# Wait placement on the weight-load and attention paths, and the dt transpose rewritten as a matmul

A Trainium2 kernel in raw Bass, reviewed for correctness before it was run.

## The reference

~~~python
import math
import jax, jax.numpy as jnp
from jax import lax
import numpy as np
D_MODEL = 1024
BATCH = 1
SEQ = 1024
DEPTH = 2
D_MIX = D_MODEL
EPS = 1e-5
ATTN_HEADS = 4
ATTN_QK_DIM = 64
ATTN_V_DIM = 2 * ATTN_QK_DIM
ATTN_WIDTH = ATTN_HEADS * ATTN_V_DIM
Q_BLOCK = 128
ROPE_THETA = 500000.0
ROT_DIM = ATTN_QK_DIM // 4
SC_WIDTH = 256
SC_CONV = 3
SSD_HEADS = 4
SSD_HEAD_DIM = 64
SSD_WIDTH = SSD_HEADS * SSD_HEAD_DIM
SSD_GROUPS = 2
SSD_STATE = 128
SSD_HEADS_PER_GROUP = SSD_HEADS // SSD_GROUPS
SSD_CONV = 3
SSD_CHUNK = 128
SSD_XBC = SSD_WIDTH + 2 * SSD_GROUPS * SSD_STATE
D_FF = 2816
FFN_CONV = 3
Q_COLS = ATTN_HEADS * 2 * ATTN_QK_DIM
K_COLS = Q_COLS
V_COLS = ATTN_WIDTH
_SEG = [Q_COLS, K_COLS, V_COLS, SC_WIDTH, SC_WIDTH, SC_WIDTH, SSD_WIDTH, SSD_XBC, SSD_HEADS, SSD_HEADS]
SPLITS = [int(v) for v in np.cumsum(_SEG)[:-1]]
IN_COLS = int(sum(_SEG))
kernel_name = "hymba_style_bidir_diffattn_shortconv_ssd"
F32 = jnp.float32
def rms_norm(x, g):
    xf = x.astype(F32)
    y = xf * lax.rsqrt(jnp.mean(xf * xf, axis=-1, keepdims=True) + EPS)
    return (y * g.astype(F32)).astype(x.dtype)
def conv_centered(t, w, bias=None):
    K = w.shape[0]
    pad = K // 2
    S = t.shape[1]
    tp = jnp.pad(t, ((0, 0), (pad, pad), (0, 0)))
    out = tp[:, 0:S] * w[0]
    for k in range(1, K):
        out = out + tp[:, k:k + S] * w[k]
    if bias is not None:
        out = out + bias
    return out
def partial_rotary(t, cos, sin):
    half = ROT_DIM // 2
    c = cos[:, :, None, None, :].astype(t.dtype)
    s = sin[:, :, None, None, :].astype(t.dtype)
    t1 = t[..., :half]
    t2 = t[..., half:ROT_DIM]
    return jnp.concatenate([t1 * c - t2 * s, t2 * c + t1 * s, t[..., ROT_DIM:]], axis=-1)
def diff_attention(q, k, v, lam, lam_init, subln_g):
    b, S, h, _, d = q.shape
    nq = S // Q_BLOCK
    scale = d ** -0.5
    qb = q.reshape(b, nq, Q_BLOCK, h, 2, d).transpose(1, 0, 2, 3, 4, 5)
    def block(qi):
        s = jnp.einsum('bqhcd,bkhcd->bhcqk', qi, k).astype(F32) * scale
        p = jax.nn.softmax(s, axis=-1)
        w = p[:, :, 0] - lam * p[:, :, 1]
        return jnp.einsum('bhqk,bkhe->bqhe', w.astype(v.dtype), v)
    o = lax.map(block, qb)
    o = o.transpose(1, 0, 2, 3, 4).reshape(b, S, h, ATTN_V_DIM)
    o = rms_norm(o, subln_g) * (1.0 - lam_init)
    return o.reshape(b, S, h * ATTN_V_DIM)
def ssd_scan(x, dt, A, Bm, Cm):
    b, S, h, p = x.shape
    n = Bm.shape[-1]
    c = S // SSD_CHUNK
    L = SSD_CHUNK
    xd = (x * dt[..., None]).reshape(b, c, L, h, p)
    a = (dt * A).reshape(b, c, L, h).transpose(0, 3, 1, 2)
    Bc = Bm.reshape(b, c, L, h, n)
    Cc = Cm.reshape(b, c, L, h, n)
    a_cs = jnp.cumsum(a, axis=-1)
    mask = jnp.tril(jnp.ones((L, L), dtype=bool))
    seg = a_cs[..., :, None] - a_cs[..., None, :]
    Lmat = jnp.where(mask, jnp.exp(jnp.where(mask, seg, 0.0)), 0.0)
    scores = jnp.einsum('bclhn,bcshn->bhcls', Cc, Bc) * Lmat
    y_diag = jnp.einsum('bhcls,bcshp->bclhp', scores, xd)
    decay_states = jnp.exp(a_cs[..., -1:] - a_cs)
    states = jnp.einsum('bclhn,bhcl,bclhp->bchpn', Bc, decay_states, xd)
    chunk_decay = jnp.exp(a_cs[..., -1])
    def step(hstate, inp):
        st, dec = inp
        return hstate * dec[..., None, None] + st, hstate
    h0 = jnp.zeros((b, h, p, n), dtype=states.dtype)
    _, prev = lax.scan(step, h0, (states.transpose(1, 0, 2, 3, 4), chunk_decay.transpose(2, 0, 1)))
    prev = prev.transpose(1, 0, 2, 3, 4)
    y_off = jnp.einsum('bclhn,bchpn,bhcl->bclhp', Cc, prev, jnp.exp(a_cs))
    return (y_diag + y_off).reshape(b, S, h, p)
def ssd_mixer(xbc, z, dt_f, dt_b, conv_w, conv_b, dt_bias, a_log, d_skip, norm_g):
    b, S, _ = xbc.shape
    xbc = jax.nn.silu(conv_centered(xbc, conv_w, conv_b))
    xs, Bm, Cm = jnp.split(xbc, [SSD_WIDTH, SSD_WIDTH + SSD_GROUPS * SSD_STATE], axis=-1)
    xs = xs.reshape(b, S, SSD_HEADS, SSD_HEAD_DIM).astype(F32)
    Bm = jnp.repeat(Bm.reshape(b, S, SSD_GROUPS, SSD_STATE), SSD_HEADS_PER_GROUP, axis=2).astype(F32)
    Cm = jnp.repeat(Cm.reshape(b, S, SSD_GROUPS, SSD_STATE), SSD_HEADS_PER_GROUP, axis=2).astype(F32)
    A = -jnp.exp(a_log.astype(F32))
    dtb = dt_bias.astype(F32)
    dtf = jax.nn.softplus(dt_f.astype(F32) + dtb[0])
    dtr = jax.nn.softplus(dt_b.astype(F32) + dtb[1])
    flip = lambda t: jnp.flip(t, axis=1)
    y_fwd = ssd_scan(xs, dtf, A[0], Bm, Cm)
    y_bwd = flip(ssd_scan(flip(xs), flip(dtr), A[1], flip(Bm), flip(Cm)))
    y = y_fwd + y_bwd + d_skip.astype(F32)[:, None] * xs
    y = y.reshape(b, S, SSD_WIDTH) * jax.nn.silu(z.astype(F32))
    gs = SSD_WIDTH // SSD_GROUPS
    y = rms_norm(y.reshape(b, S, SSD_GROUPS, gs), norm_g.reshape(SSD_GROUPS, gs))
    return y.reshape(b, S, SSD_WIDTH).astype(z.dtype)
def setup_inputs(seed: int = 0) -> dict:
    key = jax.random.key(seed)
    ks = jax.random.split(key, 24)
    nrm = lambda k, shape, s: jax.random.normal(k, shape, dtype=F32) * s
    x = jax.random.normal(ks[0], (BATCH, SEQ, D_MODEL), dtype=F32)
    offs = jax.random.randint(ks[1], (BATCH, 1), 0, 1024, dtype=jnp.int32)
    positions = (jnp.arange(SEQ, dtype=jnp.int32)[None, :] + offs).astype(jnp.int32)
    dt0 = jnp.exp(jax.random.uniform(ks[10], (DEPTH, 2, SSD_HEADS), minval=math.log(1e-3), maxval=math.log(1e-1)))
    return {
        "x": x,
        "positions": positions,
        "norm_mix_g": 1.0 + nrm(ks[2], (DEPTH, D_MODEL), 0.02),
        "w_in": nrm(ks[3], (DEPTH, D_MODEL, IN_COLS), D_MODEL ** -0.5),
        "lam_q1": nrm(ks[4], (DEPTH, ATTN_QK_DIM), 0.1),
        "lam_k1": nrm(ks[5], (DEPTH, ATTN_QK_DIM), 0.1),
        "lam_q2": nrm(ks[6], (DEPTH, ATTN_QK_DIM), 0.1),
        "lam_k2": nrm(ks[7], (DEPTH, ATTN_QK_DIM), 0.1),
        "subln_g": 1.0 + nrm(ks[8], (DEPTH, ATTN_V_DIM), 0.02),
        "sc_conv_w": nrm(ks[9], (DEPTH, SC_CONV, SC_WIDTH), SC_CONV ** -0.5),
        "ssd_conv_w": nrm(ks[11], (DEPTH, SSD_CONV, SSD_XBC), SSD_CONV ** -0.5),
        "ssd_conv_b": nrm(ks[12], (DEPTH, SSD_XBC), 0.02),
        "ssd_dt_bias": dt0 + jnp.log(-jnp.expm1(-dt0)),
        "ssd_a_log": jnp.log(jax.random.uniform(ks[13], (DEPTH, 2, SSD_HEADS), minval=1.0, maxval=16.0)),
        "ssd_d": 1.0 + nrm(ks[14], (DEPTH, SSD_HEADS), 0.02),
        "ssd_norm_g": 1.0 + nrm(ks[15], (DEPTH, SSD_WIDTH), 0.02),
        "w_out": nrm(ks[16], (DEPTH, D_MIX, D_MODEL), D_MIX ** -0.5),
        "norm_ffn_g": 1.0 + nrm(ks[17], (DEPTH, D_MODEL), 0.02),
        "w_up": nrm(ks[18], (DEPTH, D_MODEL, 2 * D_FF), D_MODEL ** -0.5),
        "ffn_conv_w": nrm(ks[19], (DEPTH, FFN_CONV, 2 * D_FF), FFN_CONV ** -0.5),
        "ffn_conv_b": nrm(ks[20], (DEPTH, 2 * D_FF), 0.02),
        "w_down": nrm(ks[21], (DEPTH, D_FF, D_MODEL), D_FF ** -0.5),
        "final_norm_g": 1.0 + nrm(ks[22], (D_MODEL,), 0.02),
    }
def reference(x, positions, norm_mix_g, w_in, lam_q1, lam_k1, lam_q2, lam_k2, subln_g, sc_conv_w,
              ssd_conv_w, ssd_conv_b, ssd_dt_bias, ssd_a_log, ssd_d, ssd_norm_g, w_out,
              norm_ffn_g, w_up, ffn_conv_w, ffn_conv_b, w_down, final_norm_g):
    b, S, _ = x.shape
    inv_freq = ROPE_THETA ** (-jnp.arange(0, ROT_DIM, 2, dtype=F32) / ROT_DIM)
    ang = positions.astype(F32)[..., None] * inv_freq
    cos, sin = jnp.cos(ang), jnp.sin(ang)
    for l in range(DEPTH):
        lam_init = 0.8 - 0.6 * math.exp(-0.3 * l)
        h = rms_norm(x, norm_mix_g[l])
        proj = h @ w_in[l]
        q, k, v, sc_b, sc_c, sc_h, z, xbc, dt_f, dt_b = jnp.split(proj, SPLITS, axis=-1)
        q = partial_rotary(q.reshape(b, S, ATTN_HEADS, 2, ATTN_QK_DIM), cos, sin)
        k = partial_rotary(k.reshape(b, S, ATTN_HEADS, 2, ATTN_QK_DIM), cos, sin)
        v = v.reshape(b, S, ATTN_HEADS, ATTN_V_DIM)
        lam = (jnp.exp(jnp.sum(lam_q1[l].astype(F32) * lam_k1[l].astype(F32)))
               - jnp.exp(jnp.sum(lam_q2[l].astype(F32) * lam_k2[l].astype(F32))) + lam_init)
        y_attn = diff_attention(q, k, v, lam, lam_init, subln_g[l])
        y_conv = sc_b * conv_centered(sc_c * sc_h, sc_conv_w[l])
        y_ssd = ssd_mixer(xbc, z, dt_f, dt_b, ssd_conv_w[l], ssd_conv_b[l], ssd_dt_bias[l],
                          ssd_a_log[l], ssd_d[l], ssd_norm_g[l])
        y = jnp.concatenate([y_attn, y_conv.astype(y_attn.dtype), y_ssd.astype(y_attn.dtype)], axis=-1)
        x = x + (y @ w_out[l]).astype(x.dtype)
        h = rms_norm(x, norm_ffn_g[l])
        u = conv_centered(h @ w_up[l], ffn_conv_w[l], ffn_conv_b[l])
        g, u = jnp.split(u, 2, axis=-1)
        x = x + ((jax.nn.silu(g) * u) @ w_down[l]).astype(x.dtype)
    return rms_norm(x, final_norm_g)
_drawn_inputs = setup_inputs
def setup_inputs(seed=0):
    import zlib
    import numpy as np
    out = dict(_drawn_inputs(seed))
    spreads = {}
    factors = {'subln_g': 4.402,
     'ssd_conv_b': 3.117,
     'ssd_d': 7.633,
     'ssd_norm_g': 4.72,
     'norm_ffn_g': 3.275,
     'ffn_conv_b': 3.188,
     'final_norm_g': 2.827}
    for name, (base, spread) in spreads.items():
        noise = np.random.default_rng([zlib.crc32(name.encode()), seed]).standard_normal(out[name].shape)
        drawn = base * np.exp(spread * noise) if base else spread * noise
        out[name] = __import__('jax').numpy.asarray(drawn.astype(out[name].dtype))
    for name, factor in factors.items():
        out[name] = (out[name] * factor).astype(out[name].dtype)
    return out
~~~

## The kernel before

This version passed the check below.

Parts that the change does not touch are left out, as marked.

~~~python
import math
from contextlib import ExitStack
import numpy as np
import concourse.bass as bass
from concourse import mybir
F32 = mybir.dt.float32
F32R = mybir.dt.float32r
I32 = mybir.dt.int32
ALU = mybir.AluOpType
ACT = mybir.ActivationFunctionType
AX_X = mybir.AxisListType.X
P = 128
HALF = 512
EPS = 1e-5
ROPE_THETA = 500000.0
RING = 6
RAW = 3
LOOKAHEAD = 4
TWO_PI_PARTS = (6.28125, 1.93500518798828125e-3, 3.01991598196e-7)
PI_BELOW = 3.1415925
ROUND = 12582912.0
def build(nc, x, positions, norm_mix_g, w_in, lam_q1, lam_k1, lam_q2, lam_k2, subln_g, sc_conv_w,
          ssd_conv_w, ssd_conv_b, ssd_dt_bias, ssd_a_log, ssd_d, ssd_norm_g, w_out,
          norm_ffn_g, w_up, ffn_conv_w, ffn_conv_b, w_down, final_norm_g, out):
    _, S, D = x.shape
    L = w_in.shape[0]
    KT = D // P
    TB = S // P
    DQK = lam_q1.shape[1]
    DV = subln_g.shape[1]
    HEADS = 4
    ROT = DQK // 4
    R2 = ROT // 2
    HC = 2 * HEADS
    SCW = sc_conv_w.shape[2]
    SCT = SCW // P
    SSDW = ssd_norm_g.shape[1]
    XT = SSDW // P
    XBCT = ssd_conv_w.shape[2] // P
    NH = ssd_d.shape[1]
    FF = w_down.shape[1]
    FT = FF // P
    CH = 2
    NCH = FT // CH
    assert (S, D, DQK, DV, KT, TB, SCT, XT, XBCT, NH) == (1024, 1024, 64, 128, 8, 8, 2, 2, 6, 4)
    assert FT % CH == 0
    COL_Q, COL_K, COL_V, COL_SC = 0, HC * DQK, 2 * HC * DQK, 2 * HC * DQK + HEADS * DV
    COL_Z = COL_SC + 3 * SCW
    COL_XBC = COL_Z + SSDW
    COL_DT = COL_XBC + XBCT * P
    F_TILES = ([("xbc", t, COL_XBC + t * P) for t in range(XBCT)] + [("z", t, COL_Z + t * P) for t in range(XT)]
               + [(kind, t, COL_SC + n * SCW + t * P) for t in range(SCT) for kind, n in (("c", 1), ("h", 2), ("b", 0))])
    GROUPS = [("v", COL_V), ("q", COL_Q), ("k", COL_K)]
    P_DT = 0
    P_F = 4
    P_G = P_F + 2 * len(F_TILES)
    P_OUT = P_G + KT * len(GROUPS)
    P_UP0 = P_OUT + 2 * KT
    UPN = 4 * CH
    DNN = 2 * CH
    P_BODY = P_UP0 + UPN
    P_DN = P_BODY + (NCH - 1) * (UPN + DNN)
    PANELS = P_DN + DNN
    assert PANELS % RING == 0 and PANELS % RAW == 0 and (UPN + DNN) % RING == 0
    C_FW = [k * 2 * FT for k in range(3)]
    C_FB = 6 * FT
    C_G1 = 8 * FT
    C_G2 = C_G1 + KT
    C_XW = C_G2 + KT
    C_XB = C_XW + 3 * XBCT
    C_SW = C_XB + XBCT
    C_NG = C_SW + 3 * SCT
    C_SUB = C_NG + XT
    C_LAM = C_SUB + 1
    C_A = C_LAM + 1
    C_DTB = C_A + 2 * NH
    C_D = C_DTB + 2 * NH
    NPRM = C_D + XT
    INV_FREQ = [float(np.float32(ROPE_THETA) ** np.float32(-2.0 * j / ROT)) for j in range(R2)]
    LAM_INIT = [0.8 - 0.6 * math.exp(-0.3 * l) for l in range(L)]
    with ExitStack() as ctx:
        def sb(name, shape, dt=F32):
            return ctx.enter_context(nc.sbuf_tensor(name, shape, dt))
        def sem(name):
            return ctx.enter_context(nc.semaphore(name))
# ... lines 86 to 111 left out
        KB = 1024
# ... lines 113 to 127 left out
        E = h_at("E", 0, [P, 2, 2, S])
        WT = [h_at(f"WT{i}", (20 + 4 * i) * KB, [P, TB, P]) for i in range(2)]
# ... lines 130 to 138 left out
        W = [a_at(f"W{i}", (40 + 4 * i) * KB, [P, S]) for i in range(2)]
# ... lines 140 to 150 left out
        DW = TB * 2 * NH
        dtb_ = [a_at(f"dt{i}", 72 * KB + i * 4 * DW, [P, TB, 2 * NH]) for i in range(8)]
        DT_EXP, DT, DT_W, DT_DEC, DT_A, DT_CUM = (dtb_[i] for i in (2, 7, 0, 1, 4, 5))
# ... lines 154 to 171 left out
        ps = ctx.enter_context(nc.psum_tensor("ps", [P, 8, HALF], F32))
# ... lines 173 to 179 left out
        class Count:
            def __init__(self, name, n, credit=0):
                self.sem, self.n, self.credit = ctx.enter_context(nc.semaphore(name)), n, credit
# ... lines 183 to 223 left out
        STEP_A = 17
        DV_STEPS = STEP_A + 3
# ... lines 226 to 253 left out
        s_yn = Count("ssd_output_ready", 1)
        s_g = Count("group_bank_ready", (TB - 1) * len(GROUPS))
        s_ge = Count("group_rows_stored", TB * len(GROUPS))
        s_ra = Count("rotary_products", 2 * TB)
        s_rb = Count("rotary_written", 2 * TB)
        s_kh = Count("k_hi_ready", TB)
        s_kl = Count("k_lo_ready", TB)
        s_kt = Count("k_transposed", TB)
        s_ks = Count("k_stack_ready", TB)
        ITS = HEADS * TB
        s_qh = Count("q_hi_split", ITS)
# ... lines 265 to 294 left out
        STEP = UPN + DNN
        def hi_of(act, l, p, i=None, width=HALF):
            at = p if i is None else p + i * STEP
            loads = p // RAW + 1 if i is None else p // RAW + 1 + i * (STEP // RAW)
            act.wait_ge(s_raw[p % RAW], (l * (PANELS // RAW) + loads) * 16)
            wait(act, s_panel, l, at - RING + 1)
            nc.scalar.activation(whi[p % RING][:, 0:width], raw[p % RAW][:, 0:width], ACT.Copy).then_inc(s_hi.sem, 1)
        def lo_of(dve, l, p, i=None, width=HALF):
            at = p if i is None else p + i * STEP
            wait(dve, s_hi, l, at + 1)
            nc.vector.tensor_tensor(wlo[p % RING][:, 0:width], raw[p % RAW][:, 0:width],
                                    whi[p % RING][:, 0:width].bitcast(F32), ALU.subtract).then_inc(s_split.sem, 1)
        def ahead(part_of, eng, l, p, i=None):
            q = p + LOOKAHEAD
            if q < PANELS:
                part_of(eng, l, q, i)
            else:
                part_of(eng, l + 1, q - PANELS, None, width=16)
        def psum_down(n):
# ... lines 314 to 316 left out
        def _(sp):
            n_setup = 0
            def setup(dst, src):
                sp.dma_start(dst, src).then_inc(s_setup, 16)
            sp.dma_start(xin[:, :, :], x[0].rearrange("(t p) d -> p t d", p=P)).then_inc(s_xin, 16)
            for l in range(L):
                a, b, c = stage[l]
                taps = [ffn_conv_w[l, k].rearrange("(t p) -> t p", p=P) for k in range(3)]
                setup(a[0:2 * FT, :], taps[0])
                setup(a[2 * FT:4 * FT, :], taps[1])
                setup(b[0:2 * FT, :], taps[2])
                setup(b[2 * FT:4 * FT, :], ffn_conv_b[l].rearrange("(t p) -> t p", p=P))
                r = 0
                for src in (norm_mix_g[l], norm_ffn_g[l], ssd_conv_w[l].rearrange("k c -> (k c)"), ssd_conv_b[l],
                            sc_conv_w[l].rearrange("k c -> (k c)"), ssd_norm_g[l], subln_g[l]):
                    rows = src.rearrange("(t p) -> t p", p=P)
                    setup(c[r:r + rows.shape[0], :], rows)
                    r += rows.shape[0]
                assert r == C_LAM - C_G1
                for n, v in enumerate((lam_q1, lam_k1, lam_q2, lam_k2)):
                    setup(lamv[:, n, l, :], v[l].partition_broadcast(P))
                setup(prm[:, l, C_A:C_A + 2 * NH], ssd_a_log[l].rearrange("d h -> (d h)").partition_broadcast(P))
                setup(prm[:, l, C_DTB:C_DTB + 2 * NH], ssd_dt_bias[l].rearrange("d h -> (d h)").partition_broadcast(P))
                for h in range(NH):
                    g, hf = h // 2, h % 2
                    setup(prm[64 * hf:64 * hf + 64, l, C_D + g:C_D + g + 1], ssd_d[l, h:h + 1].partition_broadcast(64))
            setup(pos_i[:, :], positions[0].rearrange("(t p) -> t p", p=P))
            w_in_t = w_in.rearrange("l (k p) n -> l p k n", p=P)
            w_out_t = w_out.rearrange("l (k p) n -> l p k n", p=P)
            w_up_t = w_up.rearrange("l (k p) n -> l p k n", p=P)
            def load(l, dst, src, p, i=None):
                wait(sp, s_split, l, (p if i is None else p + i * STEP) - RAW + 1)
                sp.dma_start(dst, src).then_inc(s_raw[p % RAW], 16)
            def one(ap, l):
                return ap[bass.ds(l, 1)].rearrange("l p k n -> (l p) k n")
            def dt_slot(p):
                return raw[p % RAW][:, 0:16].rearrange("p (k n) -> p k n", n=8)
            def tiles_slot(p):
                return raw[p % RAW][:, :].rearrange("p (k c) -> p k c", c=P)
            def load_up(l, q, p, chunk, i=None):
                cols = bass.ds(chunk * (CH * P) + (q // 4) * P + ((q % 4) // 2) * FF, P)
                load(l, tiles_slot(p), one(w_up_t[:, :, 4 * (q % 2):4 * (q % 2) + 4, cols], l), p, i)
            def load_dn(l, q, p, chunk, i=None):
                src = w_down[bass.ds(l, 1), bass.ds(chunk * (CH * P) + (q % CH) * P, P),
                             (q // CH) * HALF:(q // CH + 1) * HALF].rearrange("l p n -> (l p) n")
                load(l, raw[p % RAW][:, :], src, p, i)
            with nc.sync.Fori(0, L) as l:
                for p in range(P_F):
                    load(l, dt_slot(p), one(w_in_t[:, :, 2 * p:2 * p + 2, COL_DT:COL_DT + 8], l), p)
                for n, (_, _, col) in enumerate(F_TILES):
                    for h in range(2):
                        p = P_F + 2 * n + h
                        load(l, tiles_slot(p), one(w_in_t[:, :, 4 * h:4 * h + 4, col:col + P], l), p)
                for n, (_, col) in enumerate(GROUPS):
                    for k in range(KT):
                        p = P_G + KT * n + k
                        load(l, raw[p % RAW][:, :].rearrange("p (k n) -> p k n", k=1),
                             one(w_in_t[:, :, k:k + 1, col:col + HALF], l), p)
                for n in range(KT):
                    for h in range(2):
                        p = P_OUT + 2 * n + h
                        load(l, tiles_slot(p), one(w_out_t[:, :, 4 * h:4 * h + 4, n * P:(n + 1) * P], l), p)
                for q in range(UPN):
                    load_up(l, q, P_UP0 + q, 0)
                with nc.sync.Fori(0, NCH - 1) as i:
                    for q in range(UPN):
                        load_up(l, q, P_BODY + q, i + 1, i)
                    for q in range(DNN):
                        load_dn(l, q, P_BODY + UPN + q, i, i)
                for q in range(DNN):
                    load_dn(l, q, P_DN + q, NCH - 1)
            for p in range(LOOKAHEAD):
                wait(sp, s_split, L, p - RAW + 1)
                sp.dma_start(dt_slot(p), w_in_t[0, :, 2 * p:2 * p + 2, COL_DT:COL_DT + 8]).then_inc(s_raw[p % RAW], 16)
            sp.dma_start(fg_row[:, :], final_norm_g.partition_broadcast(P)).then_inc(s_fg, 16)
            for b in range(TB):
                sp.wait_ge(s_row, b + 1)
                sp.dma_start(out[0, b * P:(b + 1) * P, :], o_row[b % 2][:, :]).then_inc(s_out[b % 2], 16)
            for i in range(2):
                sp.wait_ge(s_out[i], 16 * (TB // 2))
        N_SETUP = 16 * (L * (4 + 7 + 4 + 2 + NH) + 1)
        @block.gpsimd
        def _(pool):
            g = nc.gpsimd
            g.memset(ident[:, :], 0.0).then_inc(s_const, 1)
            g.memset(ones[:, :], 1.0).then_inc(s_const, 1)
            g.memset(capf[:, :], 0.0).then_inc(s_const, 1)
            g.memset(capb[:, :], 0.0).then_inc(s_const, 1)
            g.memset(minus_half[:, :], -0.5).then_inc(s_const, 1)
            pool.wait_ge(s_const, 5)
            g.affine_select(out=ident[:, :], in_=ident[:, :], compare_op=ALU.not_equal, fill=1.0, base=0,
                            pattern=[[-1, P]], channel_multiplier=1).then_inc(s_const, 1)
            for dst, src, fill, sign in ((upto, ones, 0.0, 1), (downto, ones, 0.0, -1),
                                         (capf, capf, -1e30, 1), (capb, capb, -1e30, -1)):
                g.affine_select(out=dst[:, :], in_=src[:, :], compare_op=ALU.is_ge, fill=fill, base=0,
                                pattern=[[sign, P]], channel_multiplier=-sign).then_inc(s_const, 1)
            def power(c_in, c_out, l, k, n):
# ... lines 414 to 431 left out
            with nc.gpsimd.Fori(0, L) as l:
# ... lines 433 to 437 left out
                with nc.gpsimd.Fori(0, HEADS) as hd:
                    for j in range(TB):
                        src = q_tok[:, j, bass.ds(hd * DV, DV)].rearrange("p (c d) -> p c d", d=DQK)
                        wait(pool, s_qh, l, hd * TB + j + 1)
                        g.tensor_tensor(qsp[j % 2][:, :, 1, :, :], src.unsqueeze(2).broadcast_to([P, 2, 2, DQK]),
                                        qsp[j % 2][:, :, 0, :, :].bitcast(F32), ALU.subtract).then_inc(s_ql.sem, 1)
                power(s_oms, s_ors, l, 1, ITS)
# ... lines 445 to 447 left out
        def _(act):
            a = nc.scalar
            def square_tile(l, k):
                if isinstance(k, int) and k % KT >= 2:
                    wait(act, s_acc, l, k - 1)
                a.activation((sq, ht[0])[k % 2][:, :], xT[:, k % KT, :], ACT.Square).then_inc(s_sq.sem, 1)
            def normed_hi(l, n):
                for k in range(KT):
                    wait(act, s_ht, l, n * KT + k + 1)
                    a.activation(ahi[:, k, :], ht[k % 2][:, :], ACT.Copy).then_inc(s_hh.sem, 1)
            def col(c):
                return pc[:, c:c + 1]
            act.sem_inc(s_qs.sem, s_qs.credit)
# ... lines 461 to 481 left out
            with nc.scalar.Fori(0, L) as l:
# ... lines 483 to 485 left out
                wait(act, s_panel, l, P_F)
                a.activation(dtT[:, :], pair(2)[0:8, :], ACT.Copy).then_inc(s_dtp.sem, 1)
                def silu_xbc(t):
                    wait(act, s_c3, l, t + 1)
                    a.activation(xbc[:, t, :], cv[t % 2][:, :], ACT.Silu).then_inc(s_xs.sem, 1)
                for n, (kind, t, _) in enumerate(F_TILES):
# ... lines 492 to 495 left out
                    if kind == "xbc":
                        if t >= 2:
                            wait(act, s_xs, l, t - 1)
                        a.activation(cv[t % 2][:, :], pair(n % 4), ACT.Identity, bias=col(C_XB + t),
                                     scale=col(C_XW + XBCT + t)).then_inc(s_c1.sem, 1)
                        if t:
                            silu_xbc(t - 1)
# ... lines 503 to 544 left out
                for n, (kind, _) in enumerate(GROUPS):
                    for k in range(KT):
                        ahead(hi_of, act, l, P_G + KT * n + k)
                    for b in range(TB):
# ... lines 549 to 553 left out
                        a.activation(dst[:, b, :], ps[:, b, :], ACT.Copy,
                                     scale=DQK ** -0.5 if kind == "q" else 1.0).then_inc(s_ge.sem, 1)
                def store_stack(b):
                    wait(act, s_kt, l, b + 1)
                    a.activation(kst[:, :, b * P:(b + 1) * P], pair(b % 4).rearrange("p (h n) -> p h n", n=P),
                                 ACT.Copy).then_inc(s_ks.sem, 1)
                for b in range(TB + 1):
                    if b < TB:
# ... lines 562 to 600 left out
                for t, src in enumerate((yc[:, 0, :], yc[:, 1, :], ys[:, 0, :], ys[:, 1, :])):
                    if t == 0:
                        wait(act, s_on, l, 1)
                    a.activation(ahi[:, HEADS + t, :], src, ACT.Copy).then_inc(s_yh.sem, 1)
                for h in range(HEADS):
                    wait(act, s_ot, l, h + 1)
                    if h == 0:
                        wait(act, s_ot, l, HEADS)
                    a.activation(ahi[:, h, :], pair(h), ACT.Identity, bias=0.0, scale=col(C_SUB)).then_inc(s_yh.sem, 1)
                for n in range(KT):
                    ahead(hi_of, act, l, P_OUT + 2 * n)
# ... lines 612 to 646 left out
                with nc.scalar.Fori(0, NCH - 1) as i:
                    up_chunk(i + 1, P_BODY, i)
                    for q in range(DNN):
                        ahead(hi_of, act, l, P_BODY + UPN + q, i)
                        if q == 0:
                            gate((i + 1) * CH + 1, 1)
                    wait(act, s_panel, l, P_BODY + UPN + DNN + i * STEP)
                    product_hi((i + 1) * CH, 0, 0)
                    product_hi((i + 1) * CH + 1, 1, 1)
# ... lines 656 to 661 left out
        def _(dve):
            v = nc.vector
            links = [0]
            def link(ins, value=None):
                links[0] += 1
                ins.then_inc(s_dlink, 1)
                dve.wait_ge(s_dlink, links[0])
            def col(c):
                return pc[:, c:c + 1]
            def add_squares(l, k):
                src = (sq, ht[0])[k % 2]
                wait(dve, s_sq, l, k + 1)
                if k % KT == 0:
                    v.tensor_copy(acc[:, :], src[:, :]).then_inc(s_acc.sem, 1)
                else:
                    wait(dve, s_acc, l, k)
                    v.tensor_tensor(acc[:, :], acc[:, :], src[:, :], ALU.add).then_inc(s_acc.sem, 1)
            def mean_squares(l, n):
                wait(dve, s_nsum, l, n + 1)
                v.tensor_scalar(small[:, 0:TB], ps[:, 0, 0:TB], 1.0 / D, EPS, ALU.mult, ALU.add).then_inc(s_ms.sem, 1)
            def diagonals(l, n, c_rs, c_dg, dst, count):
                wait(dve, c_rs, l, n + 1)
                for b in range(count):
                    last = v.tensor_scalar(dst(b), ident[:, :], rstd[:, b:b + 1], None, ALU.mult)
                last.then_inc(c_dg.sem, 1)
            def norm(l, n, gain):
# ... lines 688 to 701 left out
                lo(KT - 1)
            def taps(l, dst, src, w0, w2, c_mid, c_end, k):
                v.scalar_tensor_tensor(out=dst[:, 1:S], in0=src[:, 0:S - 1], scalar=w0, in1=dst[:, 1:S],
                                       op0=ALU.mult, op1=ALU.add).then_inc(c_mid.sem, 1)
# ... lines 706 to 753 left out
            with nc.vector.Fori(0, L) as l:
# ... lines 755 to 766 left out
                for n, (kind, t, _) in enumerate(F_TILES):
# ... lines 768 to 773 left out
                    elif kind == "h":
# ... lines 775 to 780 left out
                        for w, (dst, src) in ((t, (slice(1, S), slice(0, S - 1))),
# ... lines 782 to 784 left out
                            v.scalar_tensor_tensor(out=cv[0][:, dst], in0=cv[1][:, src], scalar=col(C_SW + w),
                                                   in1=cv[0][:, dst], op0=ALU.mult, op1=ALU.add).then_inc(s_sc.sem, 1)
                    elif kind == "b":
                        wait(dve, s_panel, l, p + 2)
# ... lines 789 to 906 left out
                with nc.vector.Fori(0, HEADS) as hd:
# ... lines 908 to 913 left out
                    def maxima(j):
                        for c in range(2):
                            wait(dve, s_s, l, 2 * (it0 + j) + c + 1)
                            v.tensor_reduce(nmax[:, j % 2, c:c + 1], pair(c), AX_X, ALU.max,
                                            negate=True).then_inc(s_mx.sem, 1)
                    q_hi(0)
                    q_hi(1)
# ... lines 921 to 981 left out
                def add_down(chunk, n, p, i=None):
                    if n % 4 == 3:
                        wait(dve, s_panel, l, p + 1 if i is None else p + 1 + i * STEP)
                    else:
                        wait(dve, s_dr, l, chunk * (KT - 2) + (n // 4) * 3 + n % 4 + 1)
                    v.tensor_tensor(xT[:, n, :], pair(psum_down(n)), xT[:, n, :], ALU.add).then_inc(s_dn.sem, 1)
# ... lines 988 to 1022 left out
        def _(pe):
            t = nc.tensor
            def k_tile(outs, w_hi, w_lo, xhi, xlo, first, last):
                for h in range(2):
                    t.matmul(outs[h], w_hi, xhi[:, h * HALF:(h + 1) * HALF], start=first, stop=False)
                for h in range(2):
                    t.matmul(outs[h], w_hi, xlo[:, h * HALF:(h + 1) * HALF], start=False, stop=False)
                for h in range(2):
                    mm = t.matmul(outs[h], w_lo, xhi[:, h * HALF:(h + 1) * HALF], start=False, stop=last)
                return mm
            def halves(k, rows=P):
                return [ps[0:rows, 2 * k + h, :] for h in range(2)]
            def feature_tile(l, p, k, i=None, ready=None):
                for h in range(2):
                    at = p + h if i is None else p + h + i * STEP
                    wait(pe, s_split, l, at + 1)
                    n = (p + h) % RING
                    for j in range(4):
                        kt = 4 * h + j
                        if ready is not None:
                            wait(pe, ready[0], l, ready[1] + kt + 1)
                        mm = k_tile(halves(k), whi[n][:, j * P:(j + 1) * P], wlo[n][:, j * P:(j + 1) * P],
                                    ahi[:, kt, :], alo[:, kt, :], kt == 0, kt == KT - 1)
                    mm.then_inc(s_panel.sem, 1)
            def square_sums(l, n):
                wait(pe, s_acc, l, n * KT + KT)
                for b in range(TB):
                    mm = t.matmul(ps[:, 0, b:b + 1], acc[:, b * P:(b + 1) * P], ones[:, 0:1], start=True, stop=True)
                mm.then_inc(s_nsum.sem, 1)
            def norm(l, n):
                square_sums(l, n)
                wait(pe, s_dg, l, n + 1)
                for b in range(TB):
                    mm = t.matmul(pair(1)[:, b * P:(b + 1) * P], ones[:, :], sq[:, b * P:(b + 1) * P],
                                  start=True, stop=True)
                mm.then_inc(s_nb.sem, 1)
            pe.sem_inc(s_panel.sem, s_panel.credit)
# ... lines 1060 to 1065 left out
            for l in range(L):
                for i, n in enumerate((4 * FT, 4 * FT, C_LAM - C_G1)):
                    t.transpose(ps[:, 3 * l + i, 0:n], stage[l][i][0:n, :], ident[0:n, 0:n]).then_inc(s_pset, 1)
            pe.wait_ge(s_dlink, 2)
            t.transpose(ps[:, 6, 0:TB], pos_f[:, :], ident[0:TB, 0:TB]).then_inc(s_pset, 1)
            pe.wait_ge(s_dset, 3)
            pe.wait_ge(s_xin, 16)
            for k in range(KT):
                if k >= 4:
                    pe.wait_ge(s_xt1, k - 3)
                for b in range(TB):
                    mm = t.transpose(pair(k % 4)[:, b * P:(b + 1) * P], xin[:, b, k * P:(k + 1) * P], ident[:, :])
                mm.then_inc(s_xt0, 1)
            with nc.tensor.Fori(0, L) as l:
                norm(l, 0)
                for p in range(P_F):
                    wait(pe, s_split, l, p + 1)
                    for j in range(2):
                        kt = 2 * p + j
                        wait(pe, s_hl, l, kt + 1)
                        mm = k_tile(halves(2, 8), whi[p % RING][:, 8 * j:8 * j + 8], wlo[p % RING][:, 8 * j:8 * j + 8],
                                    ahi[:, kt, :], alo[:, kt, :], kt == 0, kt == KT - 1)
                    mm.then_inc(s_panel.sem, 1)
                left = []
                for n, (kind, i, _) in enumerate(F_TILES):
                    if n == 2:
                        wait(pe, s_dtp, l, 1)
                    elif n == 3:
                        wait(pe, s_dv, l, 1)
                    elif n >= 4:
                        wait(pe, left[n - 4][0], l, left[n - 4][1])
                    left.append({"xbc": (s_c3, i + 1), "z": (s_z, i + 1), "c": (s_sa, i + 1),
                                 "h": (s_sc, 5 * i + 1), "b": (s_sc, 5 * i + 5)}[kind])
                    feature_tile(l, P_F + 2 * n, n % 4)
                    if n == 0:
                        wait(pe, s_dtp, l, 1)
                        for b in range(TB):
                            mm = t.transpose(ps[:, 6, b * 8:b * 8 + 8], dtT[:, b * P:(b + 1) * P], ident[0:8, 0:8])
                        mm.then_inc(s_dtt.sem, 1)
                wait(pe, s_dv, l, STEP_A)
                q4 = DW // 2
                a8 = DT_A
                t.matmul(ps[:, 0, 0:q4], upto[:, :], a8[:, :, 0:NH], start=True, stop=True)
                t.matmul(ps[:, 0, q4:DW], downto[:, :], a8[:, :, NH:2 * NH], start=True, stop=True)
                t.matmul(ps[:, 0, DW:2 * DW], ones[:, :], a8[:, :, :], start=True, stop=True).then_inc(s_cum.sem, 1)
                wait(pe, s_xs, l, XBCT)
                def chunk_tokens(c):
                    if c >= 2:
                        wait(pe, s_tok, l, c - 1)
                    for n in range(4):
                        mm = t.transpose(ps[:, 2 + c % 2, n * P:(n + 1) * P], xbc[:, n, c * P:(c + 1) * P], ident[:, :])
                    mm.then_inc(s_t1.sem, 1)
                chunk_tokens(0)
                for c in range(TB):
                    if c + 1 < TB:
                        chunk_tokens(c + 1)
                    wait(pe, s_xw, l, c + 1)
                    if c >= 2:
                        wait(pe, s_st, l, c - 1)
                    for g in range(XT):
                        mm = t.matmul(ps[:, 4 + c % 2, 2 * g * P:2 * (g + 1) * P],
                                      xb_tok[c % 2][:, SSDW + g * P:SSDW + (g + 1) * P],
                                      xw[c % 2][:, :, 2 * g:2 * g + 2, :], start=True, stop=True)
                    mm.then_inc(s_stp.sem, 1)
                def decay_rows(c):
                    if c == 0:
                        wait(pe, s_da, l, 3)
                    if c == 1:
# ... lines 1134 to 1138 left out
                    for n in range(2 * NH):
                        mm = t.matmul(rows[:, n * P:(n + 1) * P], a8[:, c, n:n + 1].broadcast_to([P, P]),
                                      (upto if n < NH else downto)[:, :], start=True, stop=True)
                    mm.then_inc(s_rows.sem, 1)
                def gram(c):
                    cols = slice(c * P, (c + 1) * P)
                    if c < 2:
                        wait(pe, s_st, l, TB)
                    else:
                        wait(pe, s_xt, l, c - 1)
                        wait(pe, s_m, l, c - 1)
                    for g in range(XT):
                        t.matmul(ps[:, 4 + c % 2, g * P:(g + 1) * P], xbc[:, 2 + g, cols], xbc[:, 4 + g, cols],
                                 start=True, stop=True)
                    for g in range(XT):
                        mm = t.transpose(ps[:, 4 + c % 2, (2 + g) * P:(3 + g) * P], xbc[:, g, cols], ident[:, :])
                    mm.then_inc(s_gx.sem, 1)
                decay_rows(0)
                gram(0)
                for c in range(TB):
# ... lines 1159 to 1168 left out
                    for h in range(NH):
# ... lines 1170 to 1177 left out
                        for n, (w, m) in enumerate(parts):
                            mm = t.matmul(o, w, m, start=n == 0, stop=n == len(parts) - 1)
                    mm.then_inc(s_y.sem, 1)
                wait(pe, s_ysq, l, 1)
                for n in range(XT * TB):
                    mm = t.matmul(ps[:, 0, n:n + 1], sqs[:, n // TB, (n % TB) * P:(n % TB + 1) * P], ones[:, 0:1],
                                  start=True, stop=True)
                mm.then_inc(s_ysum.sem, 1)
                wait(pe, s_ydg, l, 1)
                for n in range(XT * TB):
                    cols = slice((n % TB) * P, (n % TB + 1) * P)
                    mm = t.matmul(pair(1 + n // TB)[:, cols], ones[:, :], sqs[:, n // TB, cols], start=True, stop=True)
                mm.then_inc(s_ynb.sem, 1)
                for n in range(len(GROUPS)):
                    for k in range(KT):
                        p = P_G + KT * n + k
                        wait(pe, s_split, l, p + 1)
                        if n == 0 and k == 0:
                            wait(pe, s_yn, l, 1)
                        for b in range(TB):
                            if n and k == 0:
                                wait(pe, s_ge, l, TB * (n - 1) + b + 1)
                            xh, xl = ahi[:, k, b * P:(b + 1) * P], alo[:, k, b * P:(b + 1) * P]
                            w_h, w_l = whi[p % RING][:, :], wlo[p % RING][:, :]
                            t.matmul(ps[:, b, :], xh, w_h, start=k == 0, stop=False)
                            t.matmul(ps[:, b, :], xh, w_l, start=False, stop=False)
                            mm = t.matmul(ps[:, b, :], xl, w_h, start=False, stop=k == KT - 1)
                            if k == KT - 1 and b < TB - 1:
                                mm.then_inc(s_g.sem, 1)
                        mm.then_inc(s_panel.sem, 1)
                for b in range(TB):
                    wait(pe, s_kl, l, b + 1)
                    if b < 4:
                        wait(pe, s_ge, l, TB * 2 + 2 * b + 2)
                    else:
                        wait(pe, s_ks, l, b - 3)
                    for h in range(HC):
                        mm = t.transpose(pair(b % 4)[:, h * P:(h + 1) * P].bitcast(F32R),
                                         ksp[b % 2][:, h, :, :].rearrange("p a d -> p (a d)"), identr[:, :])
                    mm.then_inc(s_kt.sem, 1)
                wait(pe, s_ks, l, TB)
                with nc.tensor.Fori(0, HEADS) as hd:
                    it0 = hd * TB
                    def q_turn(j):
                        wait(pe, s_ql, l, it0 + j + 1)
                        wait(pe, s_qs, l, it0 + j)
                        for n in range(4):
                            mm = t.transpose(ps[:, 6, n * P:(n + 1) * P].bitcast(F32R),
                                             qsp[j % 2][:, n // 2, n % 2, :, :].rearrange("p a d -> p (a d)"),
                                             identr[:, :])
                        mm.then_inc(s_qt.sem, 1)
                    def scores(j):
                        wait(pe, s_qs, l, it0 + j + 1)
                        for c in range(2):
                            wait(pe, s_e, l, 2 * (it0 + j) - 1 + c)
                            for part in range(2):
                                for h in range(2):
                                    mm = t.matmul(half(c, h), qT[j % 2][:, c, part, :],
                                                  kst[:, bass.ds(hd * 2 + c, 1), h * HALF:(h + 1) * HALF]
                                                  .rearrange("p a n -> p (a n)"), start=part == 0, stop=part == 1)
                            mm.then_inc(s_s.sem, 1)
                    q_turn(0)
                    q_turn(1)
                    scores(0)
                    for j in range(TB):
                        if j + 2 < TB:
                            q_turn(j + 2)
                        if j + 1 < TB:
                            scores(j + 1)
                        wait(pe, s_w, l, it0 + j + 1)
                        wait(pe, s_we, l, it0 + j)
                        for b in range(TB):
                            mm = t.transpose(pair(2)[:, b * P:(b + 1) * P], W[j % 2][:, b * P:(b + 1) * P], ident[:, :])
                        mm.then_inc(s_wt.sem, 1)
                        wait(pe, s_we, l, it0 + j + 1)
                        wait(pe, s_os, l, it0 + j)
                        for b in range(TB):
                            mm = t.matmul(ps[:, 7, 0:DV], WT[j % 2][:, b, :], v_tok[:, b, bass.ds(hd * DV, DV)],
                                          start=b == 0, stop=b == TB - 1)
                        mm.then_inc(s_o.sem, 1)
                for h in range(HEADS):
                    wait(pe, s_on, l, h + 1)
                    for b in range(TB):
                        mm = t.transpose(pair(h)[:, b * P:(b + 1) * P], yn[:, h, b, :], ident[:, :])
                    mm.then_inc(s_ot.sem, 1)
                wait(pe, s_yl, l, KT)
# ... lines 1264 to 1268 left out
                def down_half(chunk, h, p, i=None):
                    for q in range(CH):
                        wait(pe, s_split, l, p + q + 1 if i is None else p + q + 1 + i * STEP)
                    for n in range(4):
                        m = 4 * h + n
                        if m < 4:
                            if i is None:
                                wait(pe, s_dn, l, (NCH - 1) * KT - 4 + m + 1)
                            else:
                                wait(pe, s_m3, l, 2 * CH * (i + 1) + n + 1)
                        else:
                            wait(pe, s_dn, l, chunk * KT + m - 4 + 1)
                        for q in range(CH):
# ... lines 1282 to 1288 left out
                for n in range(2 * CH):
                    feature_tile(l, P_UP0 + 2 * n, (n + 2) % 4, ready=(s_hl, KT) if n == 0 else None)
                with nc.tensor.Fori(0, NCH - 1) as i:
                    for n in range(2 * CH):
# ... lines 1293 to 1303 left out
            for b in range(TB):
                if b >= 4:
                    pe.wait_ge(s_row, b - 3)
                for k in range(KT):
                    mm = t.transpose(pair(b % 4)[:, k * P:(k + 1) * P], xT[:, k, b * P:(b + 1) * P], ident[:, :])
                mm.then_inc(s_fin, 1)
_INS = ["x", "positions", "norm_mix_g", "w_in", "lam_q1", "lam_k1", "lam_q2", "lam_k2", "subln_g", "sc_conv_w",
        "ssd_conv_w", "ssd_conv_b", "ssd_dt_bias", "ssd_a_log", "ssd_d", "ssd_norm_g", "w_out",
        "norm_ffn_g", "w_up", "ffn_conv_w", "ffn_conv_b", "w_down", "final_norm_g"]
def kernel(**inputs):
    import numpy as np
    import concourse.bacc as bacc
    from concourse.bass_utils import run_bass_kernel_spmd
    nc = bacc.Bacc("TRN2", target_bir_lowering=False, num_devices=1)
    arrays, args = {}, []
    for name in _INS:
        a = np.ascontiguousarray(inputs[name])
        arrays[f"in_{name}"] = a
        args.append(nc.dram_tensor(f"in_{name}", a.shape, mybir.dt.from_np(a.dtype), kind="ExternalInput").ap())
    out = nc.dram_tensor("out", inputs["x"].shape, F32, kind="ExternalOutput").ap()
# ... lines 1324 to 1327 left out
~~~

## The change

The edit removes or delays semaphore waits that seem to come earlier than needed. The SP queue folds the raw-slot wait of the first q panel into the load before it. The tensor engine takes the K-stack wait at the first score matmul, so the first q transposes can start while the last K block is still being stored. The small dt transposes become plain matmuls against the identity, which give the same product.

~~~diff
--- before.py
+++ after.py
@@ -343,10 +343,10 @@
             setup(pos_i[:, :], positions[0].rearrange("(t p) -> t p", p=P))
             w_in_t = w_in.rearrange("l (k p) n -> l p k n", p=P)
             w_out_t = w_out.rearrange("l (k p) n -> l p k n", p=P)
             w_up_t = w_up.rearrange("l (k p) n -> l p k n", p=P)
-            def load(l, dst, src, p, i=None):
-                wait(sp, s_split, l, (p if i is None else p + i * STEP) - RAW + 1)
+            def load(l, dst, src, p, i=None, also=False):
+                wait(sp, s_split, l, (p if i is None else p + i * STEP) - RAW + 1 + also)
                 sp.dma_start(dst, src).then_inc(s_raw[p % RAW], 16)
             def one(ap, l):
                 return ap[bass.ds(l, 1)].rearrange("l p k n -> (l p) k n")
             def dt_slot(p):
@@ -369,10 +369,14 @@
                         load(l, tiles_slot(p), one(w_in_t[:, :, 4 * h:4 * h + 4, col:col + P], l), p)
                 for n, (_, col) in enumerate(GROUPS):
                     for k in range(KT):
                         p = P_G + KT * n + k
-                        load(l, raw[p % RAW][:, :].rearrange("p (k n) -> p k n", k=1),
-                             one(w_in_t[:, :, k:k + 1, col:col + HALF], l), p)
+                        dst = raw[p % RAW][:, :].rearrange("p (k n) -> p k n", k=1)
+                        src = one(w_in_t[:, :, k:k + 1, col:col + HALF], l)
+                        if col == k == 0:
+                            sp.dma_start(dst, src).then_inc(s_raw[p % RAW], 16)
+                            continue
+                        load(l, dst, src, p, also=GROUPS[(n + 1) % len(GROUPS)][1] == 0 and k == KT - 1)
                 for n in range(KT):
                     for h in range(2):
                         p = P_OUT + 2 * n + h
                         load(l, tiles_slot(p), one(w_out_t[:, :, 4 * h:4 * h + 4, n * P:(n + 1) * P], l), p)
@@ -1099,9 +1103,10 @@
                     feature_tile(l, P_F + 2 * n, n % 4)
                     if n == 0:
                         wait(pe, s_dtp, l, 1)
                         for b in range(TB):
-                            mm = t.transpose(ps[:, 6, b * 8:b * 8 + 8], dtT[:, b * P:(b + 1) * P], ident[0:8, 0:8])
+                            mm = t.matmul(ps[:, 6, b * 8:b * 8 + 8], dtT[:, b * P:(b + 1) * P], ident[0:8, 0:8],
+                                          start=True, stop=True)
                         mm.then_inc(s_dtt.sem, 1)
                 wait(pe, s_dv, l, STEP_A)
                 q4 = DW // 2
                 a8 = DT_A
@@ -1214,9 +1219,8 @@
                     for h in range(HC):
                         mm = t.transpose(pair(b % 4)[:, h * P:(h + 1) * P].bitcast(F32R),
                                          ksp[b % 2][:, h, :, :].rearrange("p a d -> p (a d)"), identr[:, :])
                     mm.then_inc(s_kt.sem, 1)
-                wait(pe, s_ks, l, TB)
                 with nc.tensor.Fori(0, HEADS) as hd:
                     it0 = hd * TB
                     def q_turn(j):
                         wait(pe, s_ql, l, it0 + j + 1)
@@ -1227,8 +1231,10 @@
                                              identr[:, :])
                         mm.then_inc(s_qt.sem, 1)
                     def scores(j):
                         wait(pe, s_qs, l, it0 + j + 1)
+                        if j == 0:
+                            wait(pe, s_ks, l, TB)
                         for c in range(2):
                             wait(pe, s_e, l, 2 * (it0 + j) - 1 + c)
                             for part in range(2):
                                 for h in range(2):
~~~

## The check

The check is the build for the chip, then a run in the instruction-level simulator with its race detector on. The run must end, and the outputs must be finite and agree with the reference within bounds. The ways it can end:

A. it passes
B. a data race: two accesses to the same memory (SBUF, PSUM or DRAM) that nothing orders, a PSUM bank conflict among them
C. a semaphore race: a wait that different increments can meet, or an increment or clear that is not ordered with a wait and can change what the wait sees
D. deadlock or hang: instructions wait on each other for ever, whether the build finds the cycle, the simulator stops, or the run times out
E. NaN or inf turns up in an output or on the way
F. wrong values: finite, but they differ from the reference by more than the check allows
G. a read of memory that was never written or still holds another tile's data, or an access out of bounds
H. the build refuses the kernel: no space, an operand or instruction that the hardware rules do not allow, or a check of the builder such as low-precision accumulation
I. the chip stops the program with an error

## The review, before the run

**K-stack wait moved into `scores` (least trust).** Before the change, `wait(pe, s_ks, l, TB)` stood ahead of the head loop. It guarded two things: the reads of `kst`, and the PSUM banks that the K transposes had filled. The new place, `if j == 0` in `scores`, still guards `kst`. It also guards pairs 0 and 1, because the score matmuls come after it.

`q_turn(0)` and `q_turn(1)` run before `scores(0)`, and they write `ps[:, 6, n * P:(n + 1) * P]`.

- The K loop writes `pair(b % 4)`. From `halves`, pair k is banks 2k and 2k+1, so b = 7 uses pair 3, which is banks 6 and 7.
- ACT reads that pair in `store_stack(7)`, after `s_kt` reaches 8. Its completion is the eighth increment of `s_ks`.
- In the K loop, PE waits for `s_ks` only up to b - 3 = 4 at b = 7. That covers the store of b = 3, not of b = 7.

What holds `q_turn(0)` at hd = 0?

- `wait(pe, s_ql, l, it0 + j + 1)` asks for the first q split of the layer. That comes from Pool after DVE's `q_hi(0)`. DVE can reach it after its last K low part, and no visible line makes DVE or Pool wait for ACT's store.
- `wait(pe, s_qs, l, it0 + j)` has j = 0 and asks for nothing of this layer.
- PE's own order after the K transposes says nothing about ACT's read.

So PE's write of bank 6 and ACT's read of the last K block are unordered. After `s_kl` reaches 8, PE runs eight transposes and ACT then reads 1024 columns, about 1 µs at 1.2 GHz. DVE and Pool meanwhile need only two short operations, so the overlap is likely in time too. The Trainium skill's PSUM page calls a TensorE write against a ScalarE read in one bank and quadrant a collision. Even without overlap, an early write would replace K data for heads 0 to 3 of block 7.

`q_turn(1)` is safe: it needs `s_qs` of item 0, which ACT appears to increment, since it also gives that counter its credit, and ACT's program puts that after `store_stack(7)`. Heads 1 to 3 are safe because `scores(0)` of head 0 has already waited. The hazard occurs once per layer. A wait on `s_ks` in the omitted DVE or Pool lines ahead of the first q split could still close it, and nothing shown calls for one.

**Weight loads: safe.** P_G = 4 + 28 = 32, so q with k = 0 is panel 40, in raw slot 1. That slot last held panel 37, so its reuse needs `s_split` ≥ 38. Panel 39 (v, k = 7) gets `also` and waits for 39 - 3 + 1 + 1 = 38. SP issues panel 40 after it in program order. Only q has column 0, so no other load loses its wait.

`s_raw[1]` still gets 16 per load, and panel 40 is issued only after panel 37 was loaded and split. The later wait of panel 39 closes no cycle: the split of 37 needs load 37 and panel count 32, not load 39. `+ also` adds 0 elsewhere, register expressions included.

**dt matmul: safe.** The stationary operand is [8, 128] and the moving operand [8, 8], so the output is [128, 8] and equals the transpose. Multiplying by 1.0 and adding zero products changes no finite value materially. Each matmul has `start=True, stop=True`, and no accumulation group is open in bank 6 then. Feature tile 3 still waits for `s_dv`, and the single increment of `s_dtt` stays on the last matmul.

**Deadlock:** none found. ACT's K stores do not need `scores`, and ACT's first q store needs only `q_turn(0)`.

**Uninitialised reads:** `kst` is complete before the first score matmul, so no new one appears.

Chances: A 11%, B 80%, C 2%, D 1%, E 1%, F 3%, G 1%, H 1%, I 0%.
Forecast: B.

## The result

The version failed with a data race.

~~~text
PsumBankConflict: PSUM bank conflict (core 0): Activation READ(ps) and the earlier PE WRITE(ps) both use PSUM bank 6, partitions 0-31, and nothing orders them: the earlier instruction is PE instruction #1726 and engine Activation is only synchronized with PE instructions through #1722. Two engines may not access one 2048-byte PSUM bank within the same 32-partition quadrant at the same time, reads included and whether or not their bytes overlap (here partitions 0-127 on PE and 0-127 on Activation): the bank is one single-ported RAM per partition and the hardware does not arbitrate. On trn2 the NEFF runs to completion and NRT reports TRAINIUM_NC_ERROR_TYPE_PSUM_COLLISION (NRT_EXEC_COMPLETED_WITH_ERR, code 1004), a colliding read can return corrupted data and a colliding Activation or DVE write is mostly dropped; measured for every pairing of a PE write, an Activation read or write and a DVE read or write in one block, clean across quadrants and across banks. Order the two with a semaphore wait, or put them on different banks. (neuron-cc's scheduler fences such pairs, in a pass concourse does not run; Tile serializes the accesses to each PSUM bank.)
Prior Instruction I-7385 :  PE Matmult out=[dt.float32r@ps_set+3456:[[4096, 128], [1, 128]]] in=[dt.float32r@identr_set:[[128, 128], [1, 128]], dt.float32r@qsp0_63_set+384:[[512, 128], [1, 128]]] start_tensor_calc=True stop_tensor_calc=True is_transpose=True tile_size=(128, 128) tile_position=(0, 0)  update:S[q_transposed]++1
Current Instruction I-2221 : ACT Activation wait:S[k_transposed]>=R[Activation_tmp_1857] out=[dt.float32r@kst_52_set+896:[[8192, 128], [1024, 8], [1, 128]]] in=[dt.float32@ps_set+3072:[[4096, 128], [1, 1024]], 0, 1, 0] func=ActivationFunctionType.Copy  update:S[k_stack_ready]++1
~~~

## The repair

A later version passed the same check. Against the failing version:

~~~diff
--- before.py
+++ after.py
@@ -1217,29 +1217,29 @@
                     else:
                         wait(pe, s_ks, l, b - 3)
                     for h in range(HC):
                         mm = t.transpose(pair(b % 4)[:, h * P:(h + 1) * P].bitcast(F32R),
                                          ksp[b % 2][:, h, :, :].rearrange("p a d -> p (a d)"), identr[:, :])
                     mm.then_inc(s_kt.sem, 1)
                 with nc.tensor.Fori(0, HEADS) as hd:
                     it0 = hd * TB
                     def q_turn(j):
+                        if j == 0:
+                            wait(pe, s_ks, l, TB)
                         wait(pe, s_ql, l, it0 + j + 1)
                         wait(pe, s_qs, l, it0 + j)
                         for n in range(4):
                             mm = t.transpose(ps[:, 6, n * P:(n + 1) * P].bitcast(F32R),
                                              qsp[j % 2][:, n // 2, n % 2, :, :].rearrange("p a d -> p (a d)"),
                                              identr[:, :])
                         mm.then_inc(s_qt.sem, 1)
                     def scores(j):
                         wait(pe, s_qs, l, it0 + j + 1)
-                        if j == 0:
-                            wait(pe, s_ks, l, TB)
                         for c in range(2):
                             wait(pe, s_e, l, 2 * (it0 + j) - 1 + c)
                             for part in range(2):
                                 for h in range(2):
                                     mm = t.matmul(half(c, h), qT[j % 2][:, c, part, :],
                                                   kst[:, bass.ds(hd * 2 + c, 1), h * HALF:(h + 1) * HALF]
                                                   .rearrange("p a n -> p (a n)"), start=part == 0, stop=part == 1)
                             mm.then_inc(s_s.sem, 1)
                     q_turn(0)
~~~

## Which parts matter

Each of these was run through the same check:

- only the part of the repair at lines 1226 to 1226 (from `wait(pe, s_ql, l, it0 + j + 1)`) of the failing version: passed the check
- only the part of the repair at lines 1235 to 1236 (from `if j == 0:`) of the failing version: failed with a data race, as before

## Why

**The fault.** The edit took `wait(pe, s_ks, l, TB)` from in front of the head loop and put it in `scores` under `if j == 0`. In the new place it still protects `kst` and pairs 0 and 1, because the score matmuls that use them come after it. It no longer protects bank 6, which `q_turn` writes before any score matmul runs.

**Who uses bank 6.**
- The K loop transposes block b into `pair(b % 4)`. Pair k is banks 2k and 2k+1, so block 7 goes to pair 3, which is banks 6 and 7.
- ACT copies that pair into `kst` in `store_stack(7)`, after `wait(act, s_kt, l, b + 1)`. It then raises `s_ks` for the eighth time in the layer.
- `q_turn` transposes into `ps[:, 6, n * P:(n + 1) * P]`, and `q_turn(0)` comes before `scores(0)`.

**Order of events.** At block 7 PE waits for `s_ks` only up to b - 3 = 4, which covers block 3's store. After the last K transpose, PE enters the head loop. `q_turn(0)` waits for the first q split on `s_ql`, and its `s_qs` wait has it0 + j = 0 for the first head. Neither orders PE behind ACT's store of block 7. PE can therefore write bank 6 while that store is pending or running.

**The message fits.**
- The PE output starts at `ps_set+3456`. Bank 6 starts at 6 × 512 = 3072, and 3456 - 3072 = 384 = 3 × 128, so this is n = 3.
- Its input is `qsp0_63_set+384` and it raises `q_transposed`, so it belongs to a `q_turn` with even j. `q_turn(0)` is the one ahead of the moved wait.
- The ACT output is `kst_52_set+896`, and 896 = 7 × 128, so this is block 7. It reads 1024 columns from 3072, which is all of pair 3.
- ACT is synchronized with PE through #1722, and the write is #1726. Four transposes of one `q_turn` would be #1723 to #1726, so #1722 is probably the last K transpose, whose increment ACT waited for.

**The repair.** The added `if j == 0: wait(pe, s_ks, l, TB)` at the head of `q_turn` makes PE wait for all eight stores before `q_turn` writes bank 6. With only that part, the version passed. With only the removal from `scores`, it failed with a data race as before. So the added wait is the cure. The removal only drops a wait that `q_turn(0)` now makes redundant.

This is a real order and does not merely quiet the check: `s_ks` is raised by the ACT instruction that reads the bank. Block 7 is the last K block in pair 3, so a smaller count would not cover it. For the first head, the order is again that of the version before the change, so the overlap sought there is given up. For later heads the wait is already met.

The SP load change and the dt matmul have nothing to do with the fault. Both remain in the version that passed.

**Not settled.** The message does not name the layer. It gives PE's write as the earlier of the two, but no run shows whether `kst` received q data or how far the outputs would have moved. Putting `q_turn` on a bank that no K store uses might keep the overlap, but `pair(b % 4)` covers all eight banks, so the K loop would have to change too. Not run.

## On a chip

Yes, if the two accesses overlap: the Trainium skill's PSUM page reports, measured on trn2, that a TensorE write and a ScalarE read in one bank and quadrant raise `PSUM_COLLISION` (status 1004) and that the colliding read mostly returns wrong data. By the code, a PE write that lands before ACT's read would put q values into the K stack of block 7 with no collision at all. How often either would happen depends on timing that no run shows.

## The review in hindsight

The review forecast B and named the fault that the tool reported. The deciding step was to ask what the old wait protected besides `kst`: "It guarded two things: the reads of `kst`, and the PSUM banks that the K transposes had filled." It then counted block 7 to pair 3 and banks 6 and 7, and found that PE had waited only for "b - 3 = 4". It checked both waits in `q_turn(0)` and saw that neither covers ACT's last store.

It also said that a wait in the omitted DVE or Pool lines could close the gap, and the run showed that none did.

One detail is inexact. It said an early write would replace "K data for heads 0 to 3 of block 7". Bank 6 holds the values 0 to 3 of the loop `for h in range(HC)`. By `kst[:, bass.ds(hd * 2 + c, 1)` those are both components of attention heads 0 and 1.

## What to carry to other kernels

When a wait is moved later, list every buffer and PSUM bank it protected, not only the one its name suggests, and check each instruction between the old place and the new one against that list. Here the semaphore spoke for the K stack in SBUF, but its increment also meant that the PSUM pair behind it had been read. Map banks with numbers where two phases address PSUM differently, here `pair(b % 4)` against `ps[:, 6, ...]`. On trn2 a TensorE write and a ScalarE read in one bank and quadrant need an order even if their bytes do not overlap.
